# A change to a kernel

A Trainium2 kernel in Tile. Each change is traced through the code before it is run; then its result is given, and at the end why.

## The inputs

From the reference program:

~~~python
D_MODEL = 1024
BATCH = 1
SEQ = 1024
DEPTH = 2
MIX_WIDTH = D_MODEL
MLA_WIDTH = D_MODEL // 2
SSM_WIDTH = MIX_WIDTH - MLA_WIDTH
V_HEAD = 64
N_HEADS = MLA_WIDTH // V_HEAD
QK_NOPE = 64
QK_ROPE = 32
Q_LORA = D_MODEL // 4
KV_LORA = D_MODEL // 8
ROPE_BASE = 10000.0
Q_BLOCK = 128
ATTN_SCALE = 1.0 / math.sqrt(QK_NOPE + QK_ROPE)
SSM_CH = 16
SSM_GROUPS = SSM_WIDTH // SSM_CH
SSM_STATE = 64
STEP_MIN = 0.001
STEP_MAX = 0.1
OFF_KV = Q_LORA
OFF_KR = OFF_KV + KV_LORA
OFF_SSM = OFF_KR + QK_ROPE
IN_WIDTH = OFF_SSM + SSM_WIDTH
N_EXPERT_GROUPS = 4
EXPERTS_PER_GROUP = 8
N_EXPERTS = N_EXPERT_GROUPS * EXPERTS_PER_GROUP
TOP_K = 2
D_EXPERT = D_MODEL // 4
DISPATCH_BLOCK = 128
PLE_DIM = 256
EPS = 1e-6
kernel_name = "hymba_mla_s5_hiermoe_ple"
~~~

The reference program's inputs, by name, type and shape:

~~~text
x: float32 [1, 1024, 1024]
p: float32 [2, 1, 1024, 256]
positions: int32 [1, 1024]
g_mix_norm: float32 [2, 1024]
w_in: float32 [2, 1024, 928]
g_q_lat: float32 [2, 256]
w_q_up: float32 [2, 256, 768]
g_kv_lat: float32 [2, 128]
w_kv_up: float32 [2, 128, 1024]
ssm_a_re: float32 [2, 32, 64]
ssm_a_im: float32 [2, 32, 64]
ssm_b_re: float32 [2, 32, 64, 16]
ssm_b_im: float32 [2, 32, 64, 16]
ssm_c_re: float32 [2, 32, 16, 64]
ssm_c_im: float32 [2, 32, 16, 64]
ssm_d: float32 [2, 32, 16]
ssm_log_step: float32 [2, 32]
w_glu: float32 [2, 512, 512]
b_glu: float32 [2, 512]
g_attn_out: float32 [2, 512]
g_ssm_out: float32 [2, 512]
w_out: float32 [2, 1024, 1024]
g_moe_norm: float32 [2, 1024]
w_group_router: float32 [2, 1024, 4]
b_group_router: float32 [2, 4]
w_expert_router: float32 [2, 1024, 32]
b_expert_router: float32 [2, 32]
w_exp_gate: float32 [2, 32, 1024, 256]
w_exp_up: float32 [2, 32, 1024, 256]
w_exp_down: float32 [2, 32, 256, 1024]
g_ple_norm: float32 [2, 1024]
w_ple_gate: float32 [2, 1024, 1024]
w_ple_proj: float32 [2, 256, 1024]
g_final: float32 [1024]
~~~

## The kernel

This version passes the check below. Parts that the changes do not touch are left out, as marked.

~~~python
import math
from contextlib import ExitStack
import numpy as np
import concourse.bass as bass
import concourse.tile as tile
from concourse import mybir
from concourse.bass import ds
from concourse.masks import make_identity
F32 = mybir.dt.float32
F32R = mybir.dt.float32r
BF = mybir.dt.bfloat16
I32 = mybir.dt.int32
AF = mybir.ActivationFunctionType
OP = mybir.AluOpType
AX = mybir.AxisListType
PSUM = bass.MemoryType.PSUM
DRAM = bass.MemoryType.DRAM
D = 1024
S = 1024
NL = 2
NT = 8
H = 8
EPS = 1e-6
INW = 928
# ... lines 25 to 30 stand in the diff
PD = 256
SCALE = 1.0 / math.sqrt(96.0)
TWO_PI_HI = 6.28125
TWO_PI_MID = float(np.float32(np.float16(2 * math.pi - TWO_PI_HI)))
TWO_PI_LO = 2 * math.pi - TWO_PI_HI - TWO_PI_MID
MAGIC = 12582912.0
def body(ctx, tc, io, out, dbg=None):
    nc = tc.nc
    V, A, G, T = nc.vector, nc.scalar, nc.gpsimd, nc.tensor
    dma = nc.sync.dma_start
# ... lines 41 to 43 left out
    def pool(name, bufs, side, **kw):
        return tc.alloc_tile_pool(name=name, bufs=bufs, side=side, reuse_waits="tile", **kw)
    def bcast_row(ap, n):
        return bass.AP(tensor=ap.tensor, offset=ap.offset, ap=[[0, 128], [1, n]])
    const = ctx.enter_context(tc.tile_pool(name="const", bufs=1, side="left"))
    dram = ctx.enter_context(tc.tile_pool(name="dram", bufs=1, space=DRAM))
    st = ctx.enter_context(tc.tile_pool(name="st", bufs=4, side="left"))
    junk = ctx.enter_context(tc.tile_pool(name="junk", bufs=1, side="left"))
    ps = ctx.enter_context(tc.tile_pool(name="ps", bufs=2, space=PSUM))
    def big():
        return ps.tile([128, 1024], F32, name="big", tag="big")
    def trp():
        return ps.tile([128, 512], F32, name="trp", tag="trp")
    def accp():
        return ps.tile([128, 512], F32, name="accp", tag="accp")
    def dump(name, ap):
        if dbg is not None and name in dbg:
            dma(dbg[name], ap)
# ... lines 62 to 68 stand in the diff
    cmd = [dram.tile([128, NG, 128], F32, name=f"cmd{l}") for l in range(NL)]
    ttd = [dram.tile([128, NG, 128], F32, name=f"ttd{l}") for l in range(NL)]
    kd = [dram.tile([16, NG, 128], F32, name=f"kd{l}") for l in range(NL)]
    cosd = [dram.tile([64, NG, 128], F32, name=f"cosd{l}") for l in range(NL)]
    sind = [dram.tile([2, 64, NG, 128], F32, name=f"sind{l}") for l in range(NL)]
    tview = lambda d: d.rearrange("(p t) c -> p t c", t=NT)
    ident = const.tile([128, 128], F32)
    make_identity(nc, ident)
    identb = const.tile([128, 128], BF)
    V.tensor_copy(identb, ident)
    nhalf = const.tile([128, 8], F32)
    V.memset(nhalf, -0.5)
    maskb = const.tile([128, 128], BF)
    trib = const.tile([128, 128], BF)
    onesb = const.tile([128, 128], BF)
    V.memset(onesb, 1.0)
    iota128 = const.tile([128, 128], F32)
# ... lines 86 to 88 left out
    code = const.tile([128, 2, NT], F32)
    desc4 = const.tile([128, 4], F32)
    desc32 = const.tile([128, 32], F32)
    thr7 = const.tile([128, 7], F32)
    iov = const.tile([128, NOV], F32)
    mask16 = const.tile([128, 16], F32)
    fold = const.tile([128, 64], F32)
    qtab = const.tile([128, S], F32)
    ktab = const.tile([128, NT, 64], F32)
    def iota(t_, pattern, base, cm):
# ... lines 99 to 105 stand in the diff
    iota(iov, [[1, NOV]], 0, 0)
    V.tensor_scalar(maskb, iota128, pcol, -1e30, op0=OP.is_gt, op1=OP.mult)
    V.tensor_scalar(trib, iota128, pcol, None, op0=OP.is_gt)
    V.memset(sg[0:64], 1.0)
    V.memset(sg[64:128], -1.0)
    V.tensor_scalar(nsg, sg, -1.0, None, op0=OP.mult)
    V.reduce_sum(mask16, ident.rearrange("p (b h) -> p h b", h=16), AX.X)
    V.reduce_sum(fold, ident.rearrange("p (b h) -> p h b", h=64), AX.X)
    def rsqrt(dst, src, scale, bias):
        n = src.shape[1]
        m = st.tile([128, n], F32, name="rsq_m")
        G.tensor_scalar(m, src, scale, bias, op0=OP.mult, op1=OP.add)
        G.tensor_tensor(dst, m, nhalf[:, :n], OP.pow)
    def rms_col(src, n, name, scale=None, dst=None):
        ss = st.tile([128, 1], F32, name=name + "ss")
        jk = junk.tile([128, n], BF, name="junk", tag="junk")
        A.activation(jk, src, AF.Square, accum_out=ss)
        rs = dst if dst is not None else st.tile([128, 1], F32, name=name + "rs")
        rsqrt(rs, ss, scale if scale else 1.0 / n, EPS)
        return rs
    def split(Hd, Ld, src):
        A.activation(Hd, src, AF.Copy)
        V.tensor_tensor(Ld, src, r(Hd), OP.subtract)
    def wsplit(Hd, Ld, raw, g):
        if g is None:
            A.activation(Hd, raw, AF.Copy)
            V.tensor_tensor(Ld, raw, r(Hd), OP.subtract)
# ... lines 133 to 147 stand in the diff
        for k4 in range(0, nk, 4):
            n = min(4, nk - k4)
            tp = trp()
            for k in range(n):
                T.transpose(tp[:, 128 * k:128 * k + 128], src[:, 128 * (k4 + k):128 * (k4 + k) + 128], ident)
            fl = lambda x: x.rearrange("p k c -> p (k c)")
            split(fl(xt[:, 0, k4:k4 + n]), fl(xt[:, 1, k4:k4 + n]), tp[:, 0:128 * n])
# ... lines 155 to 161 left out
    def step(gen, n=1):
        for _ in range(n):
            try:
                next(gen)
            except StopIteration:
                return False
        return True
    def drain(gen):
        while True:
            try:
                next(gen)
            except StopIteration as e:
                return e.value
# ... lines 175 to 189 left out
    gcols = []
    def gains(l):
        raw = st.tile([35, 128], F32, name="graw", bufs=1)
        pos = 0
        for nm, n in (("g_mix_norm", 8), ("g_q_lat", 2), ("g_kv_lat", 1), ("g_attn_out", 4),
                      ("g_ssm_out", 4), ("g_moe_norm", 8), ("g_ple_norm", 8)):
# ... lines 196 to 199 left out
        gc = const.tile([128, 35], F32, name=f"gc{l}")
# ... lines 201 to 241 left out
    def cmul(eng, p, dr, di, ar, ai, br, bi, shape, name, eng2=None, tags=None):
# ... lines 243 to 252 left out
    def s5_setup(l, side):
        LG = NG
# ... lines 255 to 272 left out
        raw = s1.tile([LG, 4, NST], F32, name="lraw")
# ... lines 274 to 300 left out
        are, aim = sv(), sv()
# ... lines 302 to 307 left out
        th = sv()
# ... lines 309 to 320 left out
        den, vr, vi, lm, fr, fi, t0 = [sv() for j in range(7)]
# ... lines 322 to 332 left out
        for k in (2, 4):
            bc = lambda x: x[:, k - 1:k, :].to_broadcast([128, k, LG])
# ... lines 335 to 344 left out
        V.tensor_scalar(bs2, bs2, nsg, None, op0=OP.mult)
# ... lines 346 to 351 left out
        pr, pi = cs, sn
        for j in range(3):
            qr, qi = sv(), sv()
            cmul(V, s1, qr, qi, pr, pi, pr, pi, [LG], "cm")
            pr, pi = qr, qi
# ... lines 357 to 378 left out
        def table(gb):
# ... lines 380 to 383 left out
            t1 = sb.tile([128, 4, 8, NCH], F32, name="blt")
# ... lines 385 to 387 left out
            cm = sb.tile([128, 4, 9, NCH], F32, name="cm9")
# ... lines 389 to 441 left out
    class P1:
        def __init__(self, l, hin):
            self.l, self.hin, self.x = l, hin, {}
        def a(self, t, pool_, bufs):
            ht = pool_.tile([128, D], F32, name="ht", bufs=bufs)
# ... lines 447 to 451 left out
            xt = pool_.tile([128, 2, 8, 128], F32R, name="xt", bufs=2)
            transpose_split(xt, self.x[t], 8)
            self.x[t] = xt
        def mm(self, t, w):
# ... lines 456 to 459 left out
        def c(self, t, p1, zu):
# ... lines 461 to 463 left out
            V.tensor_copy(zu[:, :, t, :], pz[:, 512:1024].rearrange("p (g h) -> p g h", h=NCH))
            self.x[t] = zl
        def d(self, t, p1):
            zl = self.x[t]
            rq = rms_col(zl[:, 0:256], 256, "q")
            rk = rms_col(zl[:, 256:384], 128, "k")
# ... lines 470 to 478 left out
            G.tensor_copy(zs[:, 384:512].rearrange("p (a c) -> p a c", c=32), ka[:, None, :].to_broadcast([128, 4, 32]))
            self.x[t] = zs
        def e(self, t, lat, kk0):
            zs = self.x.pop(t)
            tp = trp()
            for k in range(4):
                T.transpose(tp[:, 128 * k:128 * k + 128], zs[:, 128 * k:128 * k + 128], ident)
            split(lat[:, 0, :, t::8], lat[:, 1, :, t::8], tp[:, 0:384].rearrange("p (k c) -> p k c", c=128))
            split(kk0[64:128, 0, t::8], kk0[64:128, 1, t::8], tp[64:128, 384:512])
    def first_pools(side):
# ... lines 489 to 497 stand in the diff
        latp = pool("lat", 1, X)
        lat = latp.tile([128, 2, 3, S], F32R, name="lat")
        filler = None
        if l == 0:
            kka, kk0, wp = first_pools(Y)
            p1 = pool("p1", 2, Y)
            p1o = P1(0, hin)
            p1o.a(0, p1, 3)
            gains(0)
            w = load_wide(wp, p1, io["w_in"][l], INW, 0, l, "win")
            filler = s5_setup(0, X)
            step(filler)
            p1o.b(0, p1)
            rope_gen(Y)
        else:
            p1 = pool("p1", 2, Y)
            kka, kk0, wp, w, p1o = nxt
        p1o.a(1, p1, 3)
        for t in range(NT):
# ... lines 517 to 523 left out
            if filler:
                step(filler, 2)
# ... lines 526 to 530 left out
        if filler:
            drain(filler)
            gains(1)
        gc = gcols[l]
        p2a = pool("p2a", 1, X)
        wq = p2a.tile([128, 2, 2, 8, 128], F32R, name="wq")
        wk = p2a.tile([128, 2, 2, 512], F32R, name="wk")
        for k in range(2):
            raw = p1.tile([128, 768], F32, name="wraw")
            dma(raw, io["w_q_up"][l][128 * k:128 * k + 128])
            qv = raw.rearrange("p (h c) -> p h c", c=96)
            for d0, s0, n in ((0, 0, 96), (96, 80, 16), (112, 64, 16)):
                wsplit(wq[:, 0, k, :, d0:d0 + n], wq[:, 1, k, :, d0:d0 + n], qv[:, :, s0:s0 + n], gc[:, 8 + k:9 + k])
        for j in range(2):
            raw = p1.tile([128, 512], F32, name="wraw")
            dma(raw.rearrange("p (h c) -> p h c", c=64),
                io["w_kv_up"][l].rearrange("p (h two c) -> p h two c", two=2, c=64)[:, :, j, :])
# ... lines 548 to 562 stand in the diff
            T.matmul(pv, lat[:, 0, 2, cs_], wk[:, 0, 1], start=True, stop=False)
            T.matmul(pv, lat[:, 0, 2, cs_], wk[:, 1, 1], start=False, stop=False)
            T.matmul(pv, lat[:, 1, 2, cs_], wk[:, 0, 1], start=False, stop=True)
            V.tensor_copy(vt[:, i, :], pv)
        def k_proj(j, c):
            cc = slice(512 * c, 512 * c + 512)
            pk = accp()
# ... lines 570 to 572 left out
            for hh in range(2):
                kt = kk[(2 * j + hh) % 3]
                src = pk[64 * hh:64 * hh + 64]
                A.activation(kt[0:64, 0, cc], src, AF.Copy)
                V.tensor_tensor(kt[0:64, 1, cc], src, r(kt[0:64, 0, cc]), OP.subtract)
        def q_proj(h, c):
            cc = slice(512 * c, 512 * c + 512)
            if c == 0:
                qh[h] = p2.tile([128, 2, S], F32R, name="qq", bufs=2)
            pq = accp()
            for k in range(2):
# ... lines 584 to 590 stand in the diff
        def s_mm(h, i):
            n = 128 * (i + 1)
            sp_ = big()
            qs = slice(128 * i, 128 * i + 128)
            kt = kk[h % 3]
            for c0 in range(0, n, 512):
                c1 = min(n, c0 + 512)
                last = c1 == n
                T.matmul(sp_[:, c0:c1], qh[h][:, 0, qs], kt[:, 0, c0:c1], start=True, stop=False)
                T.matmul(sp_[:, c0:c1], qh[h][:, 0, qs], kt[:, 1, c0:c1], start=False, stop=False)
                T.matmul(sp_[:, c0:c1], qh[h][:, 1, qs], kt[:, 0, c0:c1], start=False, stop=not last)
            T.matmul(sp_[:, n - 128:n], identb, maskb, start=False, stop=True)
            if i == 0:
# ... lines 604 to 610 stand in the diff
            if i % 2 == 0:
                pts[h, i // 2] = p2.tile([128, 8, 256], F32, name="pt", bufs=2)
            pt, pr_ = pts[h, i // 2], prs.pop((h, i))
            for k4 in range(0, i + 1, 4):
                m = min(4, i + 1 - k4)
                tp = trp()
                for k in range(m):
                    T.transpose(tp[:, 128 * k:128 * k + 128], pr_[:, 128 * (k4 + k):128 * (k4 + k) + 128], ident)
                src = tp[:, 0:128 * m].rearrange("p (k c) -> p k c", c=128)
                dst = pt[:, k4:k4 + m, 128 * (i % 2):128 * (i % 2) + 128]
                if (i + k4 // 4) % 2:
                    A.activation(dst, src, AF.Copy)
                else:
                    V.tensor_copy(dst, src)
        def pv_mm(h, ic):
            pt = pts.pop((h, ic))
            po = accp()
            nk = 2 * ic + 2
# ... lines 629 to 633 left out
                T.matmul(po[c:c + 64, q0:256], vt[:, k, 64 * h:64 * h + 64], pt[:, k, q0:256],
                         start=(k < 2), stop=(k >= nk - 2), tile_position=(0, c))
            ot = p2.tile([128, 256], F32, name="ot", bufs=2)
            V.tensor_copy(ot, po[:, 0:256])
            V.reciprocal(rv[h][:, 2 * ic:2 * ic + 2], rv[h][:, 2 * ic:2 * ic + 2])
# ... lines 639 to 651 stand in the diff
            wg = load_wide(p4a, p4a, io["w_glu"][l], 512, None, l, "wglu", bufs=1)
# ... lines 653 to 659 stand in the diff
            def tr(t):
                xts[t] = p4a.tile([128, 2, 4, 128], F32R, name="yT")
                transpose_split(xts[t], yms[t], 4)
            tr(0)
            yield
            for t in range(NT):
                if t + 1 < NT:
                    tr(t + 1)
                pg = accp()
                mm3(pg, xts.pop(t), wg, 4, 0, 512)
                th = p4a.tile([128, 512], F32, name="th")
                V.tensor_tensor(th, pg, bglu, OP.add)
                A.activation(th, th, AF.Tanh, scale=0.5)
                V.scalar_tensor_tensor(yms[t], th, 1.0, yms[t], op0=OP.add, op1=OP.mult)
                rs = rms_col(yms[t], 512, "s", scale=1.0 / 2048)
                V.tensor_scalar(yms[t], yms[t], rs, 0.5, op0=OP.mult, op1=OP.mult)
                yield
            return yms
        zq = p2.tile([128, 128], F32, name="zq")
        V.memset(zq, 0.0)
        f4 = lambda x: x.rearrange("p g c -> p (g c)")
        def s5_gen():
            for gb in range(8):
# ... lines 683 to 689 stand in the diff
                    dma(tl["sin"][64 * a:64 * a + 64], sind[l][a, :, gs, :])
                dma(tl["cm"], cmd[l][:, gs, :])
                dma(tl["tt"], ttd[l][:, gs, :])
                tp = trp()
                for g in range(4):
                    T.transpose(tp[:, 128 * g:128 * g + 128], zu[:, 4 * gb + g].rearrange("p t h -> p (t h)"), ident)
                u = p3.tile([128, 4, 128], F32, name="u", bufs=1)
                A.activation(f4(u), tp, AF.Copy)
                yield
                pb = accp()
                for g in range(4):
                    T.matmul(pb[:, 128 * g:128 * g + 128], tl["bt"][:, g], u[:, g], start=True, stop=True)
                va = p3.tile([128, 4, 128], F32, name="va", bufs=1)
                vb = p3.tile([128, 4, 128], F32, name="vb", bufs=1)
                V.tensor_tensor(f4(va), pb, f4(tl["cos"]), OP.mult)
                V.tensor_tensor(f4(vb)[64:128], pb[0:64], f4(tl["sin"])[0:64], OP.mult)
                V.tensor_tensor(f4(vb)[0:64], pb[64:128], f4(tl["sin"])[64:128], OP.mult)
                G.tensor_tensor(f4(va), f4(va), f4(vb), OP.add)
                xs = va
                for g in range(4):
                    gg = 4 * gb + g
                    V.tensor_tensor_scan(xs[:, g], decay[:, NG * l + gg:NG * l + gg + 1].to_broadcast([128, 128]), va[:, g], 0.0, OP.mult, OP.add)
                yield
                xa = p3.tile([128, 4, 128], F32, name="xa", bufs=1)
                xb = p3.tile([128, 4, 128], F32, name="vb", bufs=1)
                G.memset(xa[:, :, 0:1], 0.0)
                G.tensor_tensor(xa[:, :, 1:128], xs[:, :, 0:127], tl["cos"][:, :, 0:127], OP.mult)
                V.tensor_tensor(f4(xb)[64:128], f4(xs)[0:64], f4(tl["sin"])[0:64], OP.mult)
                V.tensor_tensor(f4(xb)[0:64], f4(xs)[64:128], f4(tl["sin"])[64:128], OP.mult)
                G.tensor_tensor(xa[:, :, 1:128], xa[:, :, 1:128], xb[:, :, 0:127], OP.subtract)
                yield
                py = accp()
# ... lines 722 to 728 stand in the diff
        s5 = s5_gen()
        k_proj(0, 0)
        q_proj(0, 0)
        s_mm(0, 0)
        for i in range(4):
# ... lines 734 to 738 left out
        steps = [(h, i) for h in range(H) for i in range(NT)]
        glu = None
        for n, (h, i) in enumerate(steps):
# ... lines 742 to 748 left out
            if h + 1 < H:
                if i in (2, 3) and h % 2:
                    k_proj((h + 1) // 2, i - 2)
                elif i in (4, 5):
                    q_proj(h + 1, i - 4)
            if i in (1, 2, 3, 5, 6, 7) and h < 6:
# ... lines 755 to 808 stand in the diff
            ht = hts[t]
            po = big()
            for c0 in (0, 512):
# ... lines 812 to 818 stand in the diff
            xn = hts.pop(t)
            xnt = p4.tile([128, 8, 128], F32, name="xnt", bufs=1)
            for k4 in (0, 4):
                tp = trp()
                for k in range(4):
                    T.transpose(tp[:, 128 * k:128 * k + 128], xn[:, 128 * (k4 + k):128 * (k4 + k) + 128], ident)
                A.activation(xnt[:, k4:k4 + 4].rearrange("p k c -> p (k c)"), tp, AF.Copy)
            pl = accp()
            for k in range(8):
                T.matmul(pl[:, 0:36], xnt[:, k], wrt[:, k], start=(k == 0), stop=(k == 7))
            V.tensor_tensor(lg[:, t, :], pl[:, 0:36], brt, OP.add)
# ... lines 830 to 832 left out
        V.tensor_tensor(wrt, wrt, gc[:, 19:27, None].to_broadcast([128, 8, 36]), OP.mult)
        for t in range(NT):
            if t + 2 < NT:
                p4_b(t + 2)
            if t + 1 < NT:
                p4_c(t + 1)
            p4_d(t)
            if t:
# ... lines 841 to 854 stand in the diff
                raw = mo.tile([128, D], F32, name="yo")
                dma(raw, io["w_ple_proj"][l][128 * k:128 * k + 128])
                wsplit(wt[:, 0], wt[:, 1], raw, None)
            return tiles
        def pproj(wpj, t):
            pt = mo.tile([128, PD], F32, name="sl")
            dma(pt, pin[:, t, :])
            pT = mo.tile([128, 2, 2, 128], F32R, name="pT")
            transpose_split(pT, pt, 2)
            pp = big()
            for c0 in (0, 512):
                mm3(pp[:, c0:c0 + 512], pT, wpj, 2, c0, c0 + 512)
# ... lines 867 to 880 stand in the diff
            if b == 2:
                rtb.release()
            if b == 2 and l + 1 < NL:
                fill[0] = s5_setup(l + 1, X)
            if fill[0] and not step(fill[0]):
                fill[0] = None
# ... lines 887 to 904 stand in the diff
        ov = tview(out[0]) if last else tview(hnext)
        hts = {}
        def p6_l(t):
            ht = p6.tile([128, D], F32, name="ht", bufs=4)
            dma(ht, hmv[:, t, :])
            yt = p6.tile([128, 2, D], F32, name="yt")
            dma(yt, y2v[:, t])
            hts[t] = [ht, yt]
        def p6_a(t):
            ht, yt = hts[t]
            V.tensor_tensor(ht, ht, yt[:, 0], OP.add)
            V.tensor_tensor(ht, ht, yt[:, 1], OP.add)
            rs = rms_col(ht, D, "e")
            V.tensor_scalar(yt[:, 0], ht, rs, None, op0=OP.mult)
        def p6_b(t):
            xt = p6.tile([128, 2, 8, 128], F32R, name="xt")
            transpose_split(xt, hts[t][1][:, 0], 8)
            hts[t][1] = xt
        def p6_c(t):
            ht, xt = hts.pop(t)
            pg = big()
            for c0 in (0, 512):
                mm3(pg[:, c0:c0 + 512], xt, w, 8, c0, c0 + 512)
            for c0 in (0, 512):
# ... lines 929 to 935 stand in the diff
            if last:
                rf = rms_col(ht, D, "f")
                V.scalar_tensor_tensor(ht, ht, rf, gf, op0=OP.mult, op1=OP.mult)
            dma(ov[:, t, :], ht)
        p6_l(0)
        p6_l(1)
        pproj(fill[2], 4)
        pproj(fill[2], 5)
        p6_a(0)
        pproj(fill[2], 6)
        pproj(fill[2], 7)
        p6_a(1)
        fill[1].release()
        mo.release()
        rt.release()
        lgp.release()
        if not last:
            kk_w = first_pools(X)
            w_next = []
            p1n = P1(l + 1, ov)
        p6_b(0)
        for t in range(NT):
            if t + 2 < NT:
                p6_l(t + 2)
                p6_a(t + 2)
            if t + 1 < NT:
                p6_b(t + 1)
            if not last and t == NT - 1:
# ... lines 964 to 970 stand in the diff
            p1n.mm(0, w_next)
# ... lines 972 to 978 stand in the diff
        self.pools = [first]
        self.ready = {}
        self.i = 0
# ... lines 982 to 988 stand in the diff
        dma = self.nc.sync.dma_start
        def sel(nm):
            a = self.io[nm][self.l]
            return a[e] if isinstance(e, int) else a[ds(e, 1)].rearrange("o k f -> (o k) f")
        gu = []
        for k0 in (0, 4):
            wt = self.tile(second).rearrange("p (k c) -> p k c", c=512)
            for c0, nm in ((0, "w_exp_gate"), (DE, "w_exp_up")):
                dma(wt[:, :, c0:c0 + DE], sel(nm).rearrange("(k p) f -> p k f", p=128)[:, k0:k0 + 4])
            gu += [wt[:, k] for k in range(4)]
        wd = self.tile(second).rearrange("p (k c) -> p k c", c=D)
        dma(wd, sel("w_exp_down").rearrange("(k p) f -> p k f", p=128))
        return gu, wd
# ... lines 1002 to 1082 stand in the diff
        pos = t_([2, NT], "pos")
# ... lines 1084 to 1089 stand in the diff
        def slots(src, rhs, n, c0):
            pt = self.accp()
            for k in range(2):
                for t in range(NT):
                    oh = self.rtb.tile([128, 128], F32, name="oh", bufs=4)
                    (V if (t % 4) else G).tensor_scalar(oh, self.iota128, src[:, k, t:t + 1], None, op0=OP.is_equal)
                    T.matmul(pt[:, 0:3 * n], oh, rhs(k, t), start=(k == 0 and t == 0), stop=(k == 1 and t == NT - 1))
            V.tensor_scalar(drow[:, c0:c0 + n], pt[:, 0:n], -1.0, None, op0=OP.add)
            V.tensor_scalar(trow[:, c0:c0 + n], drow[:, c0:c0 + n], 1, None, op0=OP.arith_shift_right)
            A.activation(wsl[:, :, c0:c0 + n], pt[:, n:3 * n].rearrange("p (a b) -> p a b", a=2), AF.Copy)
        slots(pos, lambda k, t: R[:, k, t].rearrange("p a b -> p (a b)"), NE, 0)
        XB = 3
        self.xgs = [rt.tile([128, D], F32, name=f"xg{i}") for i in range(XB)]
        for x in self.xgs:
            G.memset(x, 0.0)
        def overflow():
            pc = self.accp()
            for j in range(8):
                T.matmul(pc[:, 0:32], self.onesb, Mb[:, j], start=(j == 0), stop=(j == 7))
# ... lines 1109 to 1111 left out
            V.tensor_tensor(cc, cnt[:, :, None].to_broadcast([128, 32, 7]), self.thr7[:, None, :].to_broadcast([128, 32, 7]), OP.is_gt)
# ... lines 1113 to 1156 left out
    def xpose(self, xg):
        T, V = self.nc.tensor, self.nc.vector
# ... lines 1159 to 1167 left out
    def up(self, xgT, wgu, col):
        nc, mo = self.nc, self.mo
# ... lines 1170 to 1178 left out
    def down(self, hd, wd, col):
        nc, mo, tc = self.nc, self.mo, self.tc
        T = nc.tensor
# ... lines 1182 to 1186 left out
        py = self.big()
# ... lines 1188 to 1190 left out
        yo = mo.tile([128, D], F32, name="yo")
# ... lines 1192 to 1199 left out
    def experts(self, extra):
        nc, tc, ew = self.nc, self.tc, self.ew
        V = nc.vector
# ... lines 1203 to 1234 left out
        drow, trow, wsl, eidi, mo = self.drow, self.trow, self.wsl, self.eidi, self.mo
# ... lines 1236 to 1238 left out
        with tc.For_i(0, nrem, 1):
            for dst in (drow, trow, wsl[:, 0], wsl[:, 1]):
                tt = mo.tile([128, NOV], dst.dtype, name="shf" + ("i" if dst.dtype == I32 else "f"))
                V.tensor_copy(tt[:, 0:n], dst[:, col + 1:NCOL])
                V.tensor_copy(dst[:, col:NCOL - 1], tt[:, 0:n])
            tt = mo.tile([128, NOV], I32, name="shfi")
            V.tensor_copy(tt[:, 0:NOV - NX], eidi[:, NX:NOV])
            V.tensor_copy(eidi[:, NX - 1:NOV - 1], tt[:, 0:NOV - NX])
            rg = nc.values_load(eidi[0:1, NX - 1:NX], engines=(mybir.EngineType.SP,), min_val=0, max_val=31)
# ... lines 1248 to 1256 left out
def kernel(**inputs):
# ... lines 1258 to 1260 left out
    arrays, io = {}, {}
    for name in _INS:
        a = np.ascontiguousarray(inputs[name])
        arrays[f"in_{name}_dram"] = a
        io[name] = nc.dram_tensor(f"in_{name}_dram", a.shape, mybir.dt.from_np(a.dtype), kind="ExternalInput").ap()
# ... lines 1266 to 1270 left out
~~~

## The check

Each version is built for the chip and then run in the instruction-level simulator with its race detector on. The run must end, and the outputs must be finite and agree with the reference within bounds. A version can fail by a data race, a semaphore race, a deadlock, NaN or inf, wrong values, a read of memory that it has not written, or a refusal by the build. The simulator fills memory that was never written with NaN and refuses most reads of bytes that still belong to an earlier tile. Tile gives a tile its slot at its first write; tiles of one tag take their slots in the order in which the code first writes them, while other ready work may be reordered; a deadlock over slots is found when the kernel is built. The race detector takes semaphore waits and drains, with what follows from them, as order. Queue order serves between TensorE's matmuls and transposes, except in the row-tile case below; on another engine it does not order a compute instruction's write after an earlier compute instruction's read, whatever the distance. It also counts as data races, when nothing orders them, two engines on one PSUM bank and 32-partition quadrant, reads included; two matmuls from different row tiles of one tiling mode into one bank and quadrant; and two Pool instructions in which different Q7 cores both read or both write the same 16 partitions, the cores being counted from each operand's start partition. A wait on an engine's compute instruction covers its earlier compute instructions. Most reads of SBUF or PSUM bytes last written under another tensor's name are refused, padding included.

## Change 1, to the kernel above

~~~diff
--- before.py
+++ after.py
@@ -25,6 +25,7 @@
 NG, NCH, NST = 32, 16, 64
 NE, DE = 32, 256
 NX = 3
+NA = 6
 SB = 1
 NOV = 16
 NCOL = NE + NOV
@@ -62,7 +63,6 @@
     hmid = [dram.tile([S, D], F32, name=f"hmid{l}") for l in range(NL)]
     hnext = dram.tile([S, D], F32, name="hnext")
     y2 = [dram.tile([2 * S, D], F32, name=f"y2{l}") for l in range(NL)]
-    od = dram.tile([S, 512], F32, name="od")
     ysd = dram.tile([S, 512], F32, name="ysd")
     ppd = dram.tile([S, D], F32, name="ppd")
     btd = [dram.tile([128, NG, 128], F32, name=f"btd{l}") for l in range(NL)]
@@ -99,7 +99,7 @@
         G.iota(t_, pattern, base=base, channel_multiplier=cm, allow_small_or_imprecise_dtypes=True)
     iota(iota128, [[1, 128]], 0, 0)
     iota(pcol, [[1, 1]], 0, 1)
-    iota(code, [[1, 2], [2, NT]], 1, 2 * NT)
+    iota(code, [[1, 2], [256, NT]], 1, 2)
     iota(desc4, [[-1, 4]], 4, 0)
     iota(desc32, [[-1, 32]], 32, 0)
     iota(thr7, [[128, 7]], 128, 0)
@@ -133,15 +133,16 @@
         else:
             A.activation(Hd, raw, AF.Copy, scale=g)
             V.scalar_tensor_tensor(Ld, raw, g, r(Hd), op0=OP.mult, op1=OP.subtract)
-    def load_k(w, stage, src, n, g, tag="wraw"):
-        raw = stage.tile([128, n], F32, name=tag)
+    def load_k(w, stage, src, n, g, tag="wraw", bufs=None):
+        raw = stage.tile([128, n], F32, name=tag, bufs=bufs)
         dma(raw, src)
         wsplit(w[:, 0], w[:, 1], raw, g)
-    def load_wide(wpool, stage, src, n, gcol0, l, name, k0=0, k1=None, tiles=None, bufs=1):
+    def load_wide(wpool, stage, src, n, gcol0, l, name, k0=0, k1=None, tiles=None, bufs=1, sbufs=None):
         tiles = [] if tiles is None else tiles
         for k in range(k0, k1 or src.shape[0] // 128):
             w = wpool.tile([128, 2, n], F32R, name=f"{name}{k}", bufs=bufs)
-            load_k(w, stage, src[128 * k:128 * k + 128], n, gcols[l][:, gcol0 + k:gcol0 + k + 1] if gcol0 is not None else None)
+            load_k(w, stage, src[128 * k:128 * k + 128], n, gcols[l][:, gcol0 + k:gcol0 + k + 1] if gcol0 is not None else None,
+                   bufs=sbufs)
             tiles.append(w)
         return tiles
     def transpose_split(xt, src, nk):
@@ -489,9 +490,10 @@
         kp = pool("kka", 1, side)
         return kp, kp.tile([128, 2, S], F32R, name="kk0"), pool("win", 1, side)
     nxt = None
-    hsrc = tview(io["x"][0])
+    hsrc = io["x"][0]
     for l in range(NL):
-        hin = hsrc
+        hrows_in = hsrc
+        hin = tview(hsrc)
         X, Y = ("left", "right") if l % 2 == 0 else ("right", "left")
         zup = pool("zu", 1, X)
         zu = zup.tile([128, NG, NT, NCH], F32, name="zu")
@@ -548,15 +550,15 @@
             wsplit(wk[:, 0, j], wk[:, 1, j], raw, gc[:, 10:11])
         p1.release()
         wp.release()
+        p3 = pool("p3", 2, X)
         p2 = pool("p2", 1, Y)
         vt = p2.tile([128, NT, 512], F32, name="vt")
+        oo = p2.tile([128, NT, 512], F32, name="oo")
         kk = [kk0] + [p2.tile([128, 2, S], F32R, name=f"kk{i}") for i in (1, 2)]
         for j in (1, 2):
             for a in range(2):
                 G.tensor_copy(kk[j][64:128, a, :], r(kk0[64:128, a, :]))
-        p3 = pool("p3", 2, Y)
-        odv = od.rearrange("(i p) c -> p i c", p=128)
-        qh, rv, pts, oos = {}, {}, {}, {}
+        qh, rv, pts = {}, {}, {}
         def v_proj(i):
             pv = accp()
             cs_ = slice(128 * i, 128 * i + 128)
@@ -584,7 +586,7 @@
                 T.matmul(pq, wq[:, 0, k, h], lat[:, 0, k, cc], start=(k == 0), stop=False)
                 T.matmul(pq, wq[:, 0, k, h], lat[:, 1, k, cc], start=False, stop=False)
                 T.matmul(pq, wq[:, 1, k, h], lat[:, 0, k, cc], start=False, stop=(k == 1))
-            qf = p2.tile([128, 512], F32, name="qf", bufs=2)
+            qf = p2.tile([128, 512], F32, name="qf")
             V.tensor_tensor(qf, pq, qtab[:, cc], OP.mult)
             split(qh[h][:, 0, cc], qh[h][:, 1, cc], qf)
         sps, prs = {}, {}
@@ -604,7 +606,7 @@
                 rv[h] = p2.tile([128, NT], F32, name="rinv", bufs=2)
             mx = st.tile([128, 1], F32, name="mx")
             V.reduce_max(mx, sp_[:, 0:n], AX.X, negate=True)
-            pr_ = p2.tile([128, S], F32, name="pr", bufs=3)
+            pr_ = p2.tile([128, S], F32, name="pr", bufs=2)
             A.activation(pr_[:, 0:n], sp_[:, 0:n], AF.Exp, bias=mx, accum_out=rv[h][:, i:i + 1])
             prs[h, i] = pr_
         def t_mm(h, i):
@@ -639,13 +641,13 @@
             pf = trp()
             for i2 in range(2):
                 T.matmul(pf[:, 64 * i2:64 * i2 + 64], ot[:, 128 * i2:128 * i2 + 128], fold, start=True, stop=True)
-            if h % 2 == 0 and ic == 0:
-                oos[0] = p2.tile([128, NT, 128], F32, name="oo", bufs=1)
-            V.tensor_tensor(oos[0][:, 2 * ic:2 * ic + 2, 64 * (h % 2):64 * (h % 2) + 64],
-                            pf[:, 0:128].rearrange("p (i c) -> p i c", c=64),
+            V.tensor_tensor(oo[:, 2 * ic:2 * ic + 2, 64 * h:64 * h + 64], pf[:, 0:128].rearrange("p (i c) -> p i c", c=64),
                             rv[h][:, 2 * ic:2 * ic + 2, None].to_broadcast([128, 2, 64]), OP.mult)
-            if h % 2 and ic == 3:
-                dma(odv[:, :, 64 * (h - 1):64 * (h - 1) + 128], oos[0])
+        ats = {}
+        def attn_norm(ymp, t):
+            ra = rms_col(oo[:, t, :], 512, "a")
+            ats[t] = ymp.tile([128, 512], F32, name=f"at{t}")
+            V.tensor_scalar(ats[t], oo[:, t, :], ra, None, op0=OP.mult)
         def glu_gen(l, ymp, p4a):
             yms = [ymp.tile([128, 512], F32, name=f"ym{t}") for t in range(NT)]
             xts = {}
@@ -653,7 +655,7 @@
             bglu = p4a.tile([128, 512], F32, name="bglu", bufs=1)
             dma(bglu, bcast_row(io["b_glu"][l], 512))
             for t in range(NT):
-                dma(yms[t], tview(ysd)[:, t, :])
+                dma(yms[t], ysd[128 * t:128 * t + 128, :])
             yield
             for t in range(NT):
                 A.activation(yms[t], yms[t], AF.Gelu_apprx_tanh)
@@ -683,7 +685,7 @@
                 gs = slice(4 * gb, 4 * gb + 4)
                 tl = {}
                 for nm in ("bt", "cm", "tt", "cos", "sin"):
-                    tl[nm] = p3.tile([128, 4, 128], F32, name="s5" + nm)
+                    tl[nm] = p3.tile([128, 4, 128], F32, name="s5" + nm, bufs=1 if nm in ("cm", "tt") else 2)
                 dma(tl["bt"], btd[l][:, gs, :])
                 for a in range(2):
                     dma(tl["cos"][64 * a:64 * a + 64], cosd[l][:, gs, :])
@@ -722,7 +724,7 @@
                 for g in range(4):
                     T.matmul(py[:, 128 * g:128 * g + 128], u[:, g], tl["tt"][:, g], start=True, stop=False)
                     T.matmul(py[:, 128 * g:128 * g + 128], xa[:, g], tl["cm"][:, g], start=False, stop=True)
-                yo = p3.tile([128, NT, 4, NCH], F32, name="yo", bufs=1)
+                yo = p3.tile([128, NT, 4, NCH], F32, name="va", bufs=1)
                 A.activation(yo.rearrange("p t g h -> p g t h"), py.rearrange("p (g t h) -> p g t h", g=4, h=NCH), AF.Copy)
                 dma(tview(ysd)[:, :, 64 * gb:64 * gb + 64], yo.rearrange("p t g h -> p t (g h)"))
                 yield
@@ -755,54 +757,70 @@
                 step(s5)
             if (h, i) == (H - 2, 5):
                 drain(s5)
+                p3.release()
                 p2a.release()
                 latp.release()
                 zup.release()
                 lgp = pool("lg", 1, X)
-                lg = lgp.tile([128, NT, 36], F32, name="lg")
-                rsm = lgp.tile([128, NT], F32, name="rsm")
-                brt = lgp.tile([128, 36], F32, name="brt")
+                woA = pool("woA", 1, X)
                 ymp = pool("ym", 1, X)
                 p4a = pool("p4a", 2, X)
+                wout = []
                 glu = glu_gen(l, ymp, p4a)
-            if glu and h == H - 1 and i in (1, 2, 4, 5, 7):
                 step(glu)
-            elif glu and h == H - 2 and i in (6, 7):
+            if (h, i) == (H - 1, 0):
+                load_wide(woA, p4a, io["w_out"][l], D, 11, l, "wout", 0, 2, wout)
+            if h == H - 1 and i in (0, 1, 3, 4, 5, 7):
                 step(glu)
+            if h == H - 1 and i in (3, 5, 7):
+                for j in (i - 3, i - 2):
+                    attn_norm(ymp, j)
         pv_mm(H - 1, 3)
-        p3.release()
+        attn_norm(ymp, 6)
+        attn_norm(ymp, 7)
         p2.release()
         kka.release()
-        ewA = pool("ewA", 8, Y)
+        ewA = pool("ewA", NA, Y)
         ew = Experts(nc, io, l, ewA)
-        wp = pool("wout", 1, Y)
-        w = []
-        load_wide(wp, p4a, io["w_out"][l], D, 11, l, "wout", 0, 3, w)
+        woB = pool("woB", 1, Y)
+        wtiles = [woB.tile([128, 2, D], F32R, name=f"wo{k}") for k in range(6)]
+        order = [2, 3, 4, 5, 1, 0]
+        def load_wout(k):
+            w_ = wtiles[order[k - 2]]
+            load_k(w_, p4a, io["w_out"][l][128 * k:128 * k + 128], D, gc[:, 11 + k:12 + k])
+            wout.append(w_)
+        load_wout(2)
+        load_wout(3)
         step(glu)
-        load_wide(wp, p4a, io["w_out"][l], D, 11, l, "wout", 3, 6, w)
+        load_wout(4)
+        load_wout(5)
         step(glu)
-        load_wide(wp, p4a, io["w_out"][l], D, 11, l, "wout", 6, 8, w)
-        yms = list(drain(glu))
+        load_wout(6)
+        load_wout(7)
+        yms = drain(glu)
+        w = wout
         p4a.release()
         p4 = pool("p4", 2, X)
+        rsm = lgp.tile([128, NT], F32, name="rsm")
+        brt = lgp.tile([128, 36], F32, name="brt")
+        lg = lgp.tile([128, NT, 36], F32, name="lg")
         dma(brt[:, 0:4], bcast_row(io["b_group_router"][l], 4))
         dma(brt[:, 4:36], bcast_row(io["b_expert_router"][l], 32))
         wrt = p4.tile([128, 8, 36], F32, name="wrt", bufs=1)
         dma(wrt[:, :, 0:4], io["w_group_router"][l].rearrange("(k p) c -> p k c", p=128))
         dma(wrt[:, :, 4:36], io["w_expert_router"][l].rearrange("(k p) c -> p k c", p=128))
-        hmv = tview(hmid[l])
-        mxs, xts, hts = {}, {}, {}
+        hrow = hmid[l].rearrange("(t p) c -> p t c", p=128)
+        xts, hts = {}, {}
+        mc = Moe(tc, io, l, gc, lg, rsm, hmid[l], y2[l], lgp, ew, locals_=dict(
+            ident=ident, trib=trib, onesb=onesb, iota128=iota128, code=code, desc4=desc4, desc32=desc32,
+            thr7=thr7, iov=iov), trp=trp, accp=accp, big=big)
         def p4_b(t):
-            at = p4.tile([128, 512], F32, name="at")
-            dma(at, tview(od)[:, t, :])
-            ra = rms_col(at, 512, "a")
-            V.tensor_scalar(at, at, ra, None, op0=OP.mult)
             ht = p4.tile([128, D], F32, name="ht", bufs=3)
-            dma(ht, hin[:, t, :])
-            mxs[t], hts[t] = at, ht
+            dma(ht, hrows_in[128 * t:128 * t + 128, :])
+            hts[t] = ht
         def p4_c(t):
             xt2 = p4.tile([128, 2, 8, 128], F32R, name="xt")
-            transpose_split(xt2[:, :, 0:4], mxs.pop(t), 4)
+            transpose_split(xt2[:, :, 0:4], ats[t], 4)
             transpose_split(xt2[:, :, 4:8], yms[t], 4)
             xts[t] = xt2
         def p4_d(t):
@@ -812,7 +830,7 @@
                 mm3(po[:, c0:c0 + 512], xts[t], w, 8, c0, c0 + 512)
             del xts[t]
             V.tensor_tensor(ht, ht, po, OP.add)
-            dma(hmv[:, t, :], ht)
+            dma(hrow[:, t, :], ht)
             rms_col(ht, D, "m", dst=rsm[:, t:t + 1])
             V.tensor_scalar(ht, ht, rsm[:, t:t + 1], None, op0=OP.mult)
         def p4_e(t):
@@ -841,14 +859,20 @@
                 p4_e(t - 1)
             if t in (2, 3):
                 ew.prefetch(t - 2)
+            if t == 6:
+                mc.choose(0, 6)
+        woB.release()
         p4_e(NT - 1)
+        mc.choose(6, 8)
         p4.release()
         ymp.release()
-        wp.release()
-        ewB = pool("ewB", 7, Y)
+        woA.release()
+        ewB = pool("ewB", 15 - NA, Y)
         ew.add(ewB)
         rt = pool("rt", 1, X)
         mo = pool("mo", 2, X)
+        rtb = pool("rtb", 1, X)
+        mc.__dict__.update(rt=rt, mo=mo, rtb=rtb)
         pin = tview(io["p"][l, 0])
         def pproj_weights(tiles):
             for k, wt in enumerate(tiles):
@@ -867,14 +891,12 @@
             pe = mo.tile([128, D], F32, name="yo")
             A.activation(pe, pp, AF.Copy)
             dma(tview(ppd)[:, t, :], pe)
-        rtb = pool("rtb", 1, X)
         wpj = pproj_weights([ewB.tile([128, 2, D], F32R, name="w8") for k in range(2)])
-        mc = Moe(tc, io, l, gc, lg, rsm, hmid[l], y2[l], rt, ew, locals_=dict(
-            ident=ident, trib=trib, onesb=onesb, iota128=iota128, code=code, desc4=desc4, desc32=desc32,
-            thr7=thr7, iov=iov, mo=mo, rtb=rtb), trp=trp, accp=accp, big=big)
-        mc.route()
+        rg = mc.route()
         for t in range(4):
+            step(rg)
             pproj(wpj, t)
+        drain(rg)
         wple = []
         fill = [None, None]
         def extra(b):
@@ -887,18 +909,19 @@
             if b == 31:
                 assert fill[0] is None
                 fill[1] = pool("wpj", 1, X)
-                fill.append(pproj_weights([fill[1].tile([128, 2, D], F32R, name=f"wpj{k}") for k in range(2)]))
+                fill.append(pproj_weights([fill[1].tile([128, 2, D], F32R, name=f"wpj{k}", bufs=1) for k in range(2)]))
             if b >= 32:
-                for k in range(3 * (b - 32), min(8, 3 * (b - 32) + 3)):
+                for k in range(2 * (b - 32), min(6, 2 * (b - 32) + 2)):
                     wt = ewA.tile([128, 2, D], F32R, name="w8")
-                    load_k(wt, mo, io["w_ple_gate"][l][128 * k:128 * k + 128], D, gc[:, 27 + k:28 + k], "yo")
+                    load_k(wt, fill[1], io["w_ple_gate"][l][128 * k:128 * k + 128], D, gc[:, 27 + k:28 + k])
                     wple.append(wt)
         mc.experts(extra)
         ewB.release()
+        hmv = tview(hmid[l])
         y2v = y2[l].rearrange("(p t k) d -> p t k d", t=NT, k=2)
         last = l == NL - 1
         p6 = pool("p6", 2, Y)
-        w = wple
+        w = wple + load_wide(p6, p6, io["w_ple_gate"][l], D, 27, l, "wpg", 6, 8, sbufs=1)
         if last:
             gf = p6.tile([128, D], F32, name="gf", bufs=1)
             dma(gf, bcast_row(io["g_final"], D))
@@ -929,7 +952,7 @@
                 cs_ = slice(c0, c0 + 512)
                 pp = p6.tile([128, 512], F32, name="pp")
                 dma(pp, tview(ppd)[:, t, cs_])
-                th = p6.tile([128, 512], F32, name="th")
+                th = p6.tile([128, 512], F32, name="th", bufs=1)
                 A.activation(th, pg[:, cs_], AF.Tanh, scale=0.5)
                 V.scalar_tensor_tensor(th, th, 1.0, pp, op0=OP.add, op1=OP.mult)
                 V.scalar_tensor_tensor(ht[:, cs_], th, 0.5, ht[:, cs_], op0=OP.mult, op1=OP.add)
@@ -964,7 +987,7 @@
                 p1n.b(0, p6)
             p6_c(t)
             if not last and 2 <= t < 6:
-                load_wide(kk_w[2], p6, io["w_in"][l + 1], INW, 0, l + 1, "win", 2 * t - 4, 2 * t - 2, w_next)
+                load_wide(kk_w[2], p6, io["w_in"][l + 1], INW, 0, l + 1, "win", 2 * t - 4, 2 * t - 2, w_next, sbufs=1)
             if not last and t == NT - 2:
                 p1n.a(0, p6, 4)
         if not last:
@@ -972,7 +995,7 @@
             nxt = (*kk_w, w_next, p1n)
         p6.release()
         ewA.release()
-        hsrc = ov
+        hsrc = hnext
 class Experts:
     def __init__(self, nc, io, l, first):
         self.nc, self.io, self.l = nc, io, l
@@ -982,7 +1005,7 @@
     def add(self, p):
         self.pools.append(p)
     def tile(self, second):
-        p = self.pools[1 if second or self.i % 15 >= 8 else 0]
+        p = self.pools[1 if second or self.i % 15 >= NA else 0]
         self.i += 1
         return p.tile([128, 2048], F32, name="w8")
     def load(self, e, second=False):
@@ -1002,81 +1025,88 @@
     def prefetch(self, e):
         self.ready[e] = self.load(e)
 class Moe:
-    def __init__(self, tc, io, l, gc, lg, rsm, hm, y2, rt, ew, locals_, trp, accp, big):
-        self.__dict__.update(tc=tc, nc=tc.nc, io=io, l=l, gc=gc, lg=lg, rsm=rsm, hm=hm, y2=y2, rt=rt, ew=ew,
+    def __init__(self, tc, io, l, gc, lg, rsm, hm, y2, lgp, ew, locals_, trp, accp, big):
+        self.__dict__.update(tc=tc, nc=tc.nc, io=io, l=l, gc=gc, lg=lg, rsm=rsm, hm=hm, y2=y2, lgp=lgp, ew=ew,
                              trp=trp, accp=accp, big=big)
         self.__dict__.update(locals_)
         self.blk = 0
         self.scat = []
+    def choose(self, t0, t1):
+        nc, lg = self.nc, self.lg
+        V, A, G = nc.vector, nc.scalar, nc.gpsimd
+        def t_(shape, name, dt=F32):
+            return self.lgp.tile([128] + shape, dt, name=name)
+        if t0 == 0:
+            self.EE = t_([2, NT, 32], "EE")
+            self.Mb = t_([NT, 32], "Mb", BF)
+            self.ww = t_([2, NT], "ww")
+        EE, Mb, ww = self.EE, self.Mb, self.ww
+        HT = t1 - t0
+        ts = slice(t0, t1)
+        bc = lambda x, n: x.to_broadcast([128, HT, n])
+        gl, el = lg[:, ts, 0:4], lg[:, ts, 4:36]
+        f = lambda shape, name: t_([6] + shape, name)[:, 0:HT]
+        gm = f([1], "gm")
+        V.reduce_max(gm, gl, AX.X)
+        geq = f([4], "geq")
+        V.tensor_tensor(geq, gl, bc(gm, 4), OP.is_equal)
+        V.tensor_tensor(geq, geq, self.desc4[:, None, :].to_broadcast([128, HT, 4]), OP.mult)
+        gi = f([1], "gi")
+        V.reduce_max(gi, geq, AX.X)
+        G1 = f([4], "G1")
+        V.tensor_tensor(G1, geq, bc(gi, 4), OP.is_equal)
+        pen = f([4], "pen")
+        V.tensor_scalar(pen, G1, -1.0, 1e30, op0=OP.add, op1=OP.mult)
+        gx = f([4], "gx")
+        V.tensor_tensor(gx, gl, bc(gm, 4), OP.subtract)
+        A.activation(gx, gx, AF.Exp)
+        em = f([32], "em")
+        em4 = em.rearrange("p t (g e) -> p t g e", e=8)
+        el4 = el.rearrange("p t (g e) -> p t g e", e=8)
+        b4 = lambda x: x[:, :, :, None].to_broadcast([128, HT, 4, 8])
+        V.tensor_tensor(em4, el4, b4(G1), OP.mult)
+        V.tensor_tensor(em4, em4, b4(pen), OP.add)
+        mm = []
+        for k in range(2):
+            m = f([1], f"m{k}")
+            V.reduce_max(m, em, AX.X)
+            mm.append(m)
+            q = f([32], "qe")
+            V.tensor_tensor(q, em, bc(m, 32), OP.is_equal)
+            V.tensor_tensor(q, q, self.desc32[:, None, :].to_broadcast([128, HT, 32]), OP.mult)
+            mi = f([1], "mi")
+            V.reduce_max(mi, q, AX.X)
+            V.tensor_tensor(EE[:, k, ts], q, bc(mi, 32), OP.is_equal)
+            if k == 0:
+                V.scalar_tensor_tensor(em, EE[:, 0, ts], -1e30, em, op0=OP.mult, op1=OP.add)
+        V.tensor_tensor(Mb[:, ts], EE[:, 0, ts], EE[:, 1, ts], OP.add)
+        gp = f([1], "gp")
+        V.reduce_sum(gp, gx, AX.X)
+        V.reciprocal(gp, gp)
+        dlt = f([1], "dlt")
+        V.tensor_tensor(dlt, mm[1], mm[0], OP.subtract)
+        A.activation(dlt, dlt, AF.Exp)
+        den = f([1], "wden")
+        V.tensor_scalar(den, dlt, 1.0, None, op0=OP.add)
+        V.reciprocal(den, den)
+        wv = lambda k: ww[:, k, ts, None]
+        V.tensor_tensor(wv(0), gp, den, OP.mult)
+        V.tensor_tensor(wv(1), wv(0), dlt, OP.mult)
     def route(self):
-        nc, rt, lg = self.nc, self.rt, self.lg
+        nc, rt = self.nc, self.rt
         V, A, G, T = nc.vector, nc.scalar, nc.gpsimd, nc.tensor
+        EE, Mb, ww = self.EE, self.Mb, self.ww
         def t_(shape, name, dt=F32):
             return (rt if name in ("drow", "trow", "wsl", "eidi") else self.rtb).tile([128] + shape, dt, name=name)
-        EE = t_([2, NT, 32], "EE")
         R = t_([2, NT, 3, 32], "R")
-        ww = t_([2, NT], "ww")
-        Mb = t_([NT, 32], "Mb", BF)
-        HT = 4
+        for i, v in enumerate((self.code, ww, self.rsm[:, None, :].to_broadcast([128, 2, NT]))):
+            G.tensor_tensor(R[:, :, :, i], EE, v[:, :, :, None].to_broadcast([128, 2, NT, 32]), OP.mult)
+        yield
         pr = self.accp()
-        for hf in range(2):
-            ts = slice(HT * hf, HT * hf + HT)
-            bc = lambda x, n: x.to_broadcast([128, HT, n])
-            gl, el = lg[:, ts, 0:4], lg[:, ts, 4:36]
-            gm = t_([HT, 1], f"gm{hf}")
-            V.reduce_max(gm, gl, AX.X)
-            geq = t_([HT, 4], f"geq{hf}")
-            V.tensor_tensor(geq, gl, bc(gm, 4), OP.is_equal)
-            V.tensor_tensor(geq, geq, self.desc4[:, None, :].to_broadcast([128, HT, 4]), OP.mult)
-            gi = t_([HT, 1], f"gi{hf}")
-            V.reduce_max(gi, geq, AX.X)
-            G1 = t_([HT, 4], f"G1{hf}")
-            V.tensor_tensor(G1, geq, bc(gi, 4), OP.is_equal)
-            pen = t_([HT, 4], f"pen{hf}")
-            V.tensor_scalar(pen, G1, -1.0, 1e30, op0=OP.add, op1=OP.mult)
-            gx = t_([HT, 4], f"gx{hf}")
-            V.tensor_tensor(gx, gl, bc(gm, 4), OP.subtract)
-            A.activation(gx, gx, AF.Exp)
-            gp = t_([HT, 1], f"gp{hf}")
-            em = t_([HT, 32], f"em{hf}")
-            em4 = em.rearrange("p t (g e) -> p t g e", e=8)
-            el4 = el.rearrange("p t (g e) -> p t g e", e=8)
-            b4 = lambda x: x[:, :, :, None].to_broadcast([128, HT, 4, 8])
-            V.tensor_tensor(em4, el4, b4(G1), OP.mult)
-            V.tensor_tensor(em4, em4, b4(pen), OP.add)
-            mm = []
-            for k in range(2):
-                m = t_([HT, 1], f"m{k}{hf}")
-                V.reduce_max(m, em, AX.X)
-                mm.append(m)
-                q = t_([HT, 32], f"q{k}{hf}")
-                V.tensor_tensor(q, em, bc(m, 32), OP.is_equal)
-                V.tensor_tensor(q, q, self.desc32[:, None, :].to_broadcast([128, HT, 32]), OP.mult)
-                mi = t_([HT, 1], f"mi{k}{hf}")
-                V.reduce_max(mi, q, AX.X)
-                V.tensor_tensor(EE[:, k, ts], q, bc(mi, 32), OP.is_equal)
-                if k == 0:
-                    V.scalar_tensor_tensor(em, EE[:, 0, ts], -1e30, em, op0=OP.mult, op1=OP.add)
-            V.tensor_tensor(Mb[:, ts], EE[:, 0, ts], EE[:, 1, ts], OP.add)
-            T.matmul(pr[:, 128 * hf:128 * hf + 128], self.trib, Mb[:, ts].rearrange("p t e -> p (t e)"), start=(hf == 0), stop=False,
-                     skip_group_check=True)
-            for j in range(HT * hf, HT * hf + HT):
-                if j < 7:
-                    T.matmul(pr[:, 32 * (j + 1):256].rearrange("p (t e) -> p t e", e=32), self.onesb,
-                             Mb[:, j:j + 1, :].to_broadcast([128, 7 - j, 32]), start=False, stop=(j == 6), skip_group_check=True)
-            V.reduce_sum(gp, gx, AX.X)
-            V.reciprocal(gp, gp)
-            dlt = t_([HT, 1], f"dlt{hf}")
-            V.tensor_tensor(dlt, mm[1], mm[0], OP.subtract)
-            A.activation(dlt, dlt, AF.Exp)
-            den = t_([HT, 1], f"wden{hf}")
-            V.tensor_scalar(den, dlt, 1.0, None, op0=OP.add)
-            V.reciprocal(den, den)
-            wv = lambda k: ww[:, k, ts, None]
-            V.tensor_tensor(wv(0), gp, den, OP.mult)
-            V.tensor_tensor(wv(1), wv(0), dlt, OP.mult)
-            for i, v in enumerate((self.code[:, :, ts], ww[:, :, ts], self.rsm[:, None, ts].to_broadcast([128, 2, HT]))):
-                G.tensor_tensor(R[:, :, ts, i], EE[:, :, ts], v[:, :, :, None].to_broadcast([128, 2, HT, 32]), OP.mult)
+        T.matmul(pr[:, 0:256], self.trib, Mb.rearrange("p t e -> p (t e)"), start=True, stop=False, skip_group_check=True)
+        for j in range(7):
+            T.matmul(pr[:, 32 * (j + 1):256].rearrange("p (t e) -> p t e", e=32), self.onesb,
+                     Mb[:, j:j + 1, :].to_broadcast([128, 7 - j, 32]), start=False, stop=(j == 6), skip_group_check=True)
         rk = t_([256], "rk")
         V.tensor_copy(rk, pr[:, 0:256])
         tmp = t_([2, NT, 32], "tmp")
@@ -1084,6 +1114,7 @@
         for k in range(2):
             V.tensor_tensor(tmp[:, k], EE[:, k], rk.rearrange("p (t e) -> p t e", e=32), OP.mult)
             V.reduce_sum(pos[:, k], tmp[:, k], AX.X)
+        yield
         drow = self.drow = t_([NCOL], "drow", I32)
         trow = self.trow = t_([NCOL], "trow", I32)
         wsl = self.wsl = t_([2, NCOL], "wsl")
~~~

### Trace

1. Hunks in order.
- `NA = 6` is new. DRAM tile `od` goes. `code` becomes `[[1, 2], [256, NT]]`, base 1, multiplier 2.
- `load_k`/`load_wide` gain stage bufs. `hsrc` becomes a row tensor, with `hin = tview(hsrc)`.
- `p3` moves to side X. `oo` becomes a `[128, 8, 512]` tile. `qf` has 1 buf, `pr` 2, s5 `cm`/`tt` 1; s5 `yo` takes tag `va`.
- `attn_norm` fills `at{t}` in `ymp`. `ysd` is read by contiguous rows.
- `woA` (X) and `woB` (Y) replace `wout`. `lgp` gets its tiles late. `hmid` is written by `hrow`.
- Routing splits into `choose` (DVE/ACT, tiles in `lgp`) and the generator `route`.
- `ewA`/`ewB` go from 8/7 to 6/9 slots. `w_ple_gate` is loaded as 6 tiles in `ewA` plus 2 in `p6`; `th` in `p6` has 1 buf.

2. Token numbering. Attention block i holds tokens 128i+p, so `oo[:, t, :]` is row 128t+p. `yo` is stored through `tview(ysd)`, row 8p+t, so `ysd[128 * t:128 * t + 128, :]` gives rows 128t+p. `ht` comes from `hrows_in[128 * t:...]` and goes to `hmid` by "(t p) c -> p t c". All four agree. `lg` and `rsm` columns are now 128t+p. `code` = 1+k+256t+2p = 2·token+k+1: p=0,t=0,k=0 gives 1; p=127,t=7,k=1 gives 2048. `drow` = code-1 and `trow` = drow>>1 are right. Phase 6 reads `hmv`, `y2v` and `ppd` all as 8p+t from global rows. Closed.

3. Does layer 1 read `hnext` correctly? `ov` is `tview(hnext)`, and `hsrc = hnext` gives both views. Reads and writes through different views of one DRAM tile are Tile's tracked dependencies. Closed.

4. Pool stacks. X: zu, lat, p2a, p3; released p3, p2a, lat, zu. Then lg, woA, ym, p4a; p4a goes, p4 comes; p4, ym, woA are released; then rt, mo, rtb over lg. `rtb` is on top at b == 2. The end releases wpj, mo, rt, lg. Y: kka, p2 released; ewA, woB; woB released; ewB, released; p6. Last in, first out holds throughout. `lgp` tiles are requested after later pools exist; the old code did likewise with `p2` tags (`qq`, `pr`) after `p3` on the same side. Closed.

5. Space in attention. X: 16384+24576+24576 (p2a), and p3 = 12288+4096+8192 = 24576, giving 90112. Y: 8192 plus p2: vt 16384, oo 16384, kk 16384, qq 16384, qf 2048, pr 8192, pt 16384, ot 2048, zq 512, rinv 64 = 94784. Sum 193088. Old: p3 30720; p2 is 94784-16384+4096+2048+4096 = 88640; sum 65536+30720+8192+88640 = 193088. Equal.

6. Space with GLU beside attention. lgp: lg 1152, rsm 32, brt 160, EE 2048, Mb 512, ww 64, scratch 32+96+32+96+96+96+768+32+32+768+32+32+32+32 = 2176; total 6144. woA 16384. ym 16384+16384. p4a: wglu 16384, bglu 2048, wraw 8192, yT 8192, th 4096 = 38912. X = 94208. With Y 102976: 197184. The base (const, st, junk) is partly unseen. The passing code had, in phase 6 of layer 0, ewA 65536 + p6 (16384·3+4096+4096+7424 = 64768) + kk0 8192 + win 59392 = 197888 over the same base. 197184 is 704 bytes less. Closed, by a narrow margin.

7. Later phases. After p2: 94208+49152+49152 = 192512, lower. Experts: ewA+ewB is 15 slots as before. lgp grew 1344 to 6144, while rtb lost 2048+64+512+2·2080 = 6784, so routing is smaller. After `rtb.release()`, `s5_setup(1, X)` sits 4800 bytes higher than before. Most of its tiles and part of `mo` are left out, so that total cannot be formed. In layer 0, phase 6 with wpj grows 3520 bytes from 161184+mo to 164704+mo; next to `first_pools` it is 49152+75776+67584 = 192512, under 197888. One open total.

8. `attn_norm(ymp, j)` at i = 3, 5, 7 reads blocks 0-1, 2-3, 4-5 for all heads. Are the head 7 columns written? The `pv_mm` calls in the loop are left out; `pv_mm(H - 1, 3)` right after the loop fits issue at i = 2ic+2, giving pairs 0, 1, 2 at i = 2, 4, 6. Blocks 6 and 7 are normalised after that last call and before `p2.release()`. Nothing printed contradicts this.

9. GLU generator. Yields: one after loads, one after `tr(0)`, eight for t; ten in all. Steps: one at creation, six in head 7, two between weight loads, so nine before `drain`, which receives the list by return. `s5` is drained before the first `ysd` load is emitted. `wtiles[order[k - 2]]` maps k 2..7 to 2,3,4,5,1,0, all distinct, and `wout` is appended in k order with gain column 11+k. Closed.

10. Single buffers. `yo` with tag `va`: `xs` is last read in the `xa` stage, `py` needs `xa`, and the ACT copy then takes the slot; the next `va` waits for yo's DMA. `cm`/`tt` for gb+1 wait on matmuls already emitted. `pr` with 2: the Exp two steps on needs pr(n) freed by transposes that do not need that Exp; other ready work may be placed first. No cycle.

11. `choose(0, 6)` runs at t == 6 after `p4_e(5)`, so lg 0..5 exist; `choose(6, 8)` follows `p4_e(7)`. Slices `[:, 0:HT]` are fully written before reading. `qe` and `mi` are reused for k = 1 after `EE[:, 0]` is formed. EE, Mb and ww are complete before `route`. The new operands are DVE, ACT or Pool on SBUF; the Pool multiply reads no PSUM.

12. `route` in PSUM: one `start=True` over columns 0:256, then j = 0 adds to 32:256, j = 3 to 128:256, j = 6 to 224:256 with stop. The Trainium skill says the first matmul clears the bank's bits and later ones add; this is one group in one bank, on one queue. `pr` is read before the second yield. Four `step(rg)` calls over two yields end harmlessly, and `drain` returns.

13. Expert slots. Prefetch 0 and 1 use i = 0..5, all in ewA. Experts 2..4 use i = 6..14 in ewB, after `ew.add`. The two `wpj` tiles precede them and are freed by `pproj(wpj, 3)`. Experts 30 and 31 use i = 90..95, mod 15 = 0..5, ewA. `wple` takes two tiles at b = 32, 33, 34, reusing those six in order. How `second` is passed is left out; the passing code held all eight ewA slots for `wple` at that point, so its overflow loads cannot have depended on ewA. `wple + load_wide(..., 6, 8)` restores eight tiles in order; the `wraw` tag takes the larger width.

14. Weighing. No certain fault appears. The riskiest new reads are `oo` by `attn_norm`, closed by the matching offsets of `pv_mm(H - 1, 3)`, and the hmid/ysd row order, closed by `code` = 2·token+k+1. The remaining risk is space around `s5_setup` in the expert phase (4800 bytes more), then the 704 byte margin. The forecast is a pass.

Verdict before the run: it passes the check (chance of passing: 80 in 100).

### Result

The version passed the check.

## Why change 1 passed

A near version deadlocked:

~~~text
DeadlockException: Deadlock detected!
Tile wraw_8435 (needed by I-8436, InstDMACopy from kernel.py::138) is waiting for a slot of tag 'wraw' (without tag= or offset=, a tile's tag is its name) of pool 'wpj' (bufs=1); all of that tag's slots are held by wraw_8430.
Tile w8_8429 (needed by I-8432, InstActivation from kernel.py::134) is waiting for a slot of tag 'w8' (without tag= or offset=, a tile's tag is its name) of pool 'ewA' (bufs=6); all of that tag's slots are held by w8_8312, w8_8317, w8_8364, w8_8369, w8_8403, w8_8408.
[cut]
~~~

From that version to this one:

~~~diff
--- before.py
+++ after.py
@@ -912,5 +912,5 @@
                 fill.append(pproj_weights([fill[1].tile([128, 2, D], F32R, name=f"wpj{k}", bufs=1) for k in range(2)]))
             if b >= 32:
-                for k in range(2 * (b - 32), 2 * (b - 32) + 2):
+                for k in range(2 * (b - 32), min(6, 2 * (b - 32) + 2)):
                     wt = ewA.tile([128, 2, D], F32R, name="w8")
                     load_k(wt, fill[1], io["w_ple_gate"][l][128 * k:128 * k + 128], D, gc[:, 27 + k:28 + k])
~~~

The place most likely to break is the six-slot pool `ewA`, which carries both expert weights and the `w_ple_gate` tiles. In the passing version `min(6, 2 * (b - 32) + 2)` stops after k = 0..5, two tiles each at b = 32, 33 and 34. These six reuse the slots of experts 30 and 31. Tiles 6 and 7 come from `p6` through `load_wide(..., 6, 8, sbufs=1)`.

The near version lacks the `min`. Its message shows a seventh request: `w8_8429` waits while six others, `w8_8312` to `w8_8408`, hold every slot. That fits one more call of `extra`, likely b = 35, asking for k = 6 and 7; the call itself is in left-out lines. The held tiles are in `wple`, last read by `p6_c`'s matmuls, whose sums for every t also read the waiting tile as `w[6]`, so they cannot be freed first. `wraw_8430` is likely the staging tile of k = 6: its split waits for `w8_8429`, so `wraw_8435` for k = 7 waits for the single `wraw` slot.

The rule comes from the message: a tile cannot get a slot while all slots of its tag are held. Before the change, eight slots and `min(8, ...)` matched. The near version gives no program, so nothing reaches a chip.

The trace in hindsight. The forecast was right. Step 13 decided it: "wple takes two tiles at b = 32, 33, 34, reusing those six in order", with the last two from `p6`. That count is true, but the step never tried a further trip such as b = 35, where only `min(6, ...)` keeps the range empty, and step 14 ranked row order and space as the risks instead. 

The pass settles the open space doubts of steps 6 and 7 for this build, and the `pr` cycle doubt of step 10. Step 8 rested on left-out `pv_mm` calls, step 7 on unseen `s5_setup` tiles, step 13 on the unseen passing of `second`, and step 10 partly on schedule.

To carry over. When a pool loses slots while a callback fills it with tiles that live until a later phase, count the tiles over every trip of the callback, including trips past the last useful one, and check the clamp does not exceed the slots available.
